# A change to a kernel

A Trainium2 kernel in raw Bass. Each change is traced through the code before it is run; then its result is given, and at the end why.

## The inputs

From the reference program:

~~~python
D_MODEL = 1024
BATCH = 1
SEQ = 256
DEPTH = 2
N_MEM = 256
D_FF = 2816
EPS = 1e-6
GLA_HEADS = 4
GLA_DK = D_MODEL // 2 // GLA_HEADS
GLA_DV = D_MODEL // GLA_HEADS
GLA_GATE_RANK = 16
GLA_GATE_TAU = 16.0
GLA_CHUNK = 64
MLA_HEADS = 8
MLA_Q_RANK = 384
MLA_KV_RANK = 256
MLA_NOPE = 128
MLA_ROPE = 64
MLA_DV = 128
ROPE_BASE = 10000.0
Q_BLOCK = 128
MEM_HEADS = 4
MEM_DH = 128
MEM_Q_WIDTH = MEM_HEADS * MEM_DH
MIX_WIDTH = D_MODEL + MEM_Q_WIDTH
GLA_WIDTHS = (GLA_HEADS * GLA_DK, GLA_HEADS * GLA_DK, GLA_HEADS * GLA_DV,
              GLA_GATE_RANK, GLA_HEADS * GLA_DV, MEM_Q_WIDTH)
GLA_IN = sum(GLA_WIDTHS)
GLA_SPLITS = tuple(int(c) for c in np.cumsum(GLA_WIDTHS)[:-1])
MLA_WIDTHS = (MLA_Q_RANK, MLA_KV_RANK, MLA_ROPE, MEM_Q_WIDTH)
MLA_IN = sum(MLA_WIDTHS)
MLA_SPLITS = tuple(int(c) for c in np.cumsum(MLA_WIDTHS)[:-1])
N_GLA = (DEPTH + 1) // 2
N_MLA = DEPTH // 2
RET_HEADS = 4
RET_QK_DIM = 128
RET_V_DIM = 256
MLSTM_HEADS = 4
MLSTM_QK_DIM = 128
def setup_inputs(seed=0):
    out = dict(first_inputs(seed))
    for name, value in second_inputs(seed + 1).items():
        if name != "x":
            out[name + "_2"] = value
    return out
def setup_inputs(seed=0):
    import zlib
    import numpy as np
    out = dict(_drawn_inputs(seed))
    spreads = {}
    factors = {'ffn1_norm': 3.849,
     'ffn2_norm': 5.106,
     'mix_norm': 2.693,
     'mem_norm': 8.0,
     'memq_norm': 8.0,
     'memk_norm': 8.0,
     'gla_b_alpha': 2.801,
     'gla_out_norm': 5.767,
     'mla_q_norm': 8.0,
     'mla_kv_norm': 8.0,
     'mla_qn_norm': 8.0,
     'mla_qr_norm': 8.0,
     'mla_kn_norm': 8.0,
     'mla_kr_norm': 8.0,
     'b_merge_2': 8.0,
     'conv_b_2': 8.0,
     'ret_norm_g_2': 26.29,
     'mlstm_norm_g_2': 190.991}
    for name, (base, spread) in spreads.items():
        noise = np.random.default_rng([zlib.crc32(name.encode()), seed]).standard_normal(out[name].shape)
        drawn = base * np.exp(spread * noise) if base else spread * noise
        out[name] = __import__('jax').numpy.asarray(drawn.astype(out[name].dtype))
    for name, factor in factors.items():
        out[name] = (out[name] * factor).astype(out[name].dtype)
    return out
~~~

## The kernel

This version passes the check below. Parts that the changes do not touch are left out, as marked.

~~~python
from contextlib import ExitStack
import numpy as np
import concourse.bass as bass
from concourse import mybir
F32 = mybir.dt.float32
F32R = mybir.dt.float32r
BF16 = mybir.dt.bfloat16
U32 = mybir.dt.uint32
ACT = mybir.ActivationFunctionType
ALU = mybir.AluOpType
AX_X = mybir.AxisListType.X
P = 128
T = 256
D = 1024
DT = D // P
FF = 2816
FPAIRS = FF // 256
SLOT = 2048
RING = 3
WARM = 12
PIECES = 4
PEEL = 2
HEADS = 4
# ... lines 24 to 46 left out
B2 = _n[0]
# ... lines 48 to 53 left out
PARAMS = {}
# ... lines 55 to 75 left out
NCONST = max(o + w for o, w in CONSTS.values())
SECOND = ("ret_decay", "ml_mask", "cos_r", "sin_r")
def steps(*names):
    at = {name: i + 1 for i, name in enumerate(names)}
    return lambda name, n=0: n * len(names) + at[name]
def build(nc, d_slots, d_x, d_mem, d_params, d_params2, d_consts, d_lngb, d_out):
    with ExitStack() as ctx:
# ... lines 83 to 86 left out
        raw = sb("raw", [P, RING, SLOT])
        whi = sb("whi", [P, RING, SLOT], F32R)
# ... lines 89 to 91 left out
        in_hi = sb("in_hi", [P, 12, T], F32R)
        in_lo = sb("in_lo", [P, 12, T], F32R)
# ... lines 94 to 96 left out
        consts = sb("consts", [P, NCONST])
        ws_at = -(-nc.sbuf_base // 32) * 32
        ws = sb("ws", [P, 9 * 2048])
        first_w = nc.alloc_sbuf_tensor_at("first_w", [P, 4, SLOT], F32R, offset=ws_at + 10240 * 4)
        vr_hi = nc.alloc_sbuf_tensor_at("vr_hi", [P, 2, 1024], F32R, offset=ws_at + 12288 * 4)
        vr_lo = nc.alloc_sbuf_tensor_at("vr_lo", [P, 2, 1024], F32R, offset=ws_at + 8192 * 4)
        pr_hi = nc.alloc_sbuf_tensor_at("pr_hi", [P, 4, 384], F32R, offset=ws_at + 6144 * 4)
        pr_lo = nc.alloc_sbuf_tensor_at("pr_lo", [P, 4, 384], F32R, offset=ws_at + 14336 * 4)
        vl_hi = nc.alloc_sbuf_tensor_at("vl_hi", [P, 2, 1024], F32R, offset=ws_at + 14336 * 4)
        vl_lo = nc.alloc_sbuf_tensor_at("vl_lo", [P, 2, 1024], F32R, offset=ws_at + 4096 * 4)
        pl_hi = nc.alloc_sbuf_tensor_at("pl_hi", [P, 4, 384], F32R, offset=ws_at + 8192 * 4)
        pl_lo = nc.alloc_sbuf_tensor_at("pl_lo", [P, 4, 384], F32R, offset=ws_at + 0)
# ... lines 109 to 113 left out
        ps = ctx.enter_context(nc.psum_tensor("ps", [P, 8, 512], F32))
        def const(name):
            o, w = CONSTS[name]
            return consts[:, o:o + w]
        def par(name, i=0):
            o, _ = PARAMS[name]
# ... lines 120 to 149 left out
        hi_ready, lo_ready, slot_used = sem("hi_ready"), sem("lo_ready"), sem("slot_used")
        consts_set = sem("consts_set")
        evicted = sem("evicted")
# ... lines 153 to 156 left out
        piece_full = [[sem(f"piece{c}_{i}") for i in range(PIECES - 1)] + [raw_full[c]] for c in range(3)]
# ... lines 158 to 175 left out
        ret_act, ret_dve, ret_pe = sem("ret_act"), sem("ret_dve"), sem("ret_pe")
        ml_act, ml_dve, ml_pe = sem("ml_act"), sem("ml_dve"), sem("ml_pe")
# ... lines 178 to 183 left out
        v_low, p_high, p_low, one_set = sem("v_low"), sem("p_high"), sem("p_low"), sem("one_set")
# ... lines 185 to 195 left out
        def act_hi(act, c, r=0):
            j = c % RING
            act.wait_ge(raw_full[j], 16 * (c // RING + 1) + 16 * r)
            if c >= RING or not isinstance(r, int):
                act.wait_ge(slot_used, c - 2 + 3 * r)
            act.activation(whi[:, j], raw[:, j], ACT.Copy).then_inc(hi_ready, 1)
        def dve_lo(dve, c, r=0):
# ... lines 203 to 208 stand in the diff
            w = slice(i * PIECE, (i + 1) * PIECE)
            act.activation(whi[:, c, w], raw[:, c, w], ACT.Copy).then_inc(hi_ready if i == PIECES - 1 else piece_hi, 1)
        def dve_piece_lo(dve, c, i):
            if i == PIECES - 1:
                dve.wait_ge(hi_ready, c + 1)
            else:
                dve.wait_ge(piece_hi, (PIECES - 1) * c + i + 1)
            w = slice(i * PIECE, (i + 1) * PIECE)
            dve.tensor_tensor(wlo[:, c, w], raw[:, c, w], whi[:, c, w].bitcast(F32), ALU.subtract)\
                .then_inc(lo_ready if i == PIECES - 1 else piece_lo, 1)
        def pe_piece(pe, c, k):
            i, part = divmod(k, DT // PIECES)
            if part == 0:
                if i == PIECES - 1:
                    pe.wait_ge(lo_ready, c + 1)
                else:
                    pe.wait_ge(piece_lo, (PIECES - 1) * c + i + 1)
        def pe_weight(pe, out, j, o, hi, lo, start, stop, n=P):
            pe.matmul(out, whi[:, j, o:o + n], hi, start=start, stop=False, skip_group_check=True)
            pe.matmul(out, whi[:, j, o:o + n], lo, start=False, stop=False, skip_group_check=True)
            return pe.matmul(out, wlo[:, j, o:o + n], hi, start=False, stop=stop, skip_group_check=True)
        def pe_pair(pe, out, j, at=range(DT)):
            for m in range(2):
                for k in range(DT):
                    last = pe_weight(pe, out[:, m * T:(m + 1) * T], j, k * 256 + m * P, in_hi[:, at[k]], in_lo[:, at[k]],
# ... lines 234 to 281 left out
        def pe_acc_slot(pe, j, hi, lo, first=False):
# ... lines 283 to 287 left out
        def act_split(act, src, hi):
            act.activation(hi, src, ACT.Copy).then_inc(split_hi, 1)
        def dve_split(dve, n, src, hi, lo):
            dve.wait_ge(split_hi, n + 1)
            dve.tensor_tensor(lo, src, hi.bitcast(F32), ALU.subtract).then_inc(split_lo, 1)
        RA = steps("log", "factor")
        def act_rms_square(act, src, squares):
            act.activation(squares, src, ACT.Square).then_inc(rms_sq, 1)
        def act_rms_factor(act, n, sums, factor, dim, exact=False):
            act.wait_ge(rms_pe, n + 1)
            act.activation(factor, sums, ACT.Ln, scale=1.0 / dim, bias=eps[:, 0:1]).then_inc(rms_act, 1)
            if exact:
                act_log_exp(act)
            act.wait_ge(rms_act, RA("log", n))
# ... lines 302 to 313 left out
        def pool_squares(pool, n, ready, src, sq, step, done):
            first = n * (SQUARE_STEPS - 1)
            for i in range(4):
# ... lines 317 to 320 left out
                if i:
                    pool.wait_ge(step, first + 2 * i)
                    pool.tensor_tensor(sq[:, 0:2], sq[:, 0:2], v, ALU.add).then_inc(done if i == 3 else step, 1)
# ... lines 324 to 336 left out
        def ffn_banks(f):
            up0, sums = (3, 6) if is_first(f) else (6, 3)
# ... lines 339 to 341 left out
        def pe_ffn(pe, f, c, r3, parts=None, between=None):
            fb = f * FPAIRS
            up0_ps, ffn_sums = ffn_banks(f)
            def gate(i, s, i3, out):
                pe.wait_ge(lo_ready, c + s + 1 + 3 * r3 + 3 * i3)
                pe.wait_ge(ffn_silu, fb + i)
                pe_pair(pe, out, (c + s) % RING).then_inc(slot_used, 1)
            def up(i, s, i3, out):
                pe.wait_ge(lo_ready, c + s + 1 + 3 * r3 + 3 * i3)
                pe.wait_ge(ffn_mul, fb + i)
                pe_pair(pe, out, (c + s) % RING).then_inc(slot_used, 1)
            def down(i, s, i3, hi, lo, first=False):
                pe.wait_ge(lo_ready, c + s + 1 + 3 * r3 + 3 * i3)
                pe.wait_ge(ffn_hl, fb + i + 1)
                pe_acc_slot(pe, (c + s) % RING, lambda kk: hi[:, kk], lambda kk: lo[:, kk], first).then_inc(slot_used, 1)
# ... lines 357 to 362 left out
            else:
                hi_part, lo_part = parts or (lambda k: pe.wait_ge(fin_hi, DT * f + k + 1),
                                             lambda k: pe.wait_ge(fin_lo, DT * f + k + 1))
                pe.wait_ge(lo_ready, c + 2 + 3 * r3)
# ... lines 367 to 389 left out
            pe.wait_ge(lo_ready, c + FFN_SLOTS + 3 * r3)
# ... lines 391 to 397 left out
        def act_first_hi(act, c, u):
            j = c % RING
            act.wait_ge(raw_full[j], 16 * (c // RING + 1))
            act.activation(first_hi(u), raw[:, j], ACT.Copy).then_inc(hi_ready, 1)
        def dve_first_lo(dve, c, u):
            j = c % RING
            dve.wait_ge(hi_ready, c + 1)
            dve.tensor_tensor(first_lo(u), raw[:, j], first_hi(u).bitcast(F32), ALU.subtract).then_inc(lo_ready, 1)
# ... lines 406 to 413 left out
        def act_tok_hi(act, m, t):
            for h in range(2):
                act.wait_ge(y_turned, 4 * m + 2 * t + h + 1)
                src = turn_bank(m, t, h).rearrange("p (a b) -> p a b", a=4)
                act.activation(in_hi[:, 4 * h:4 * h + 4, t * P:(t + 1) * P], src, ACT.Copy).then_inc(tok_hi, 1)
        def dve_tok_lo(dve, m, t):
            for h in range(2):
# ... lines 421 to 423 left out
                dve.tensor_tensor(in_lo[:, k, a], src, in_hi[:, k, a].bitcast(F32), ALU.subtract).then_inc(tok_lo, 1)
# ... lines 425 to 437 left out
        def pe_first_pair(pe, outs, m, c, half):
            for t in range(2):
                a, o = slice(t * P, (t + 1) * P), outs[t]
                for g in range(2):
                    w_hi, w_lo = first_hi(g), first_lo(g)
                    if t == 0:
                        pe.wait_ge(lo_ready, c + g + 1)
# ... lines 445 to 459 left out
        def pe_down_part(pe, j, hi, lo, t, h, first=False):
# ... lines 461 to 562 left out
        def act_ffn(act, f, c, r3, normed, after_first=None, then=None):
# ... lines 564 to 626 left out
        def dve_ffn(dve, f, c, r3, normed, before_last=None, then=None):
# ... lines 628 to 683 left out
        def dve_add(dve, i, slots, scale, then=None):
            for k in range(DT):
# ... lines 686 to 689 left out
                dve.scalar_tensor_tensor(x[:, k], acc[:, k], scale, x[:, k], ALU.mult, ALU.add).then_inc(x_done, 1)
# ... lines 691 to 694 left out
        AP_, AD, AA = steps("scores", "turned", "out"), steps("max", "neg", "recip", "probs"), steps("exp", "copied")
# ... lines 696 to 734 left out
        def dve_att_max(dve, n, b, probs):
            row_max, neg_max, _, _ = att_rows(n)
            src = att_ps(n, b)
            dve.wait_ge(att_pe[n], AP_("scores"))
            if n in ATT_MLA:
                dve.tensor_tensor(att_view(n, probs), src, bcast(const("causal"), ATT_HEADS[n]), ALU.add).then_inc(att_masked, 1)
# ... lines 741 to 747 left out
        def act_att_exp(act, n, b, probs):
            _, neg_max, row_sum, _ = att_rows(n)
# ... lines 750 to 757 left out
        def dve_att_scale(dve, n, probs):
            _, _, row_sum, row_rec = att_rows(n)
            dve.wait_ge(att_act[n], AA("exp"))
# ... lines 761 to 766 left out
        def act_att_turned(act, n, b, probs_t):
            act.wait_ge(att_pe[n], AP_("turned"))
            act.activation(att_view(n, probs_t), att_ps(n, b), ACT.Copy).then_inc(att_act[n], 1)
# ... lines 770 to 774 left out
        def pe_out_part(pe, c, i, at, kk, ms):
            j = (c + i) % RING
            if kk == 0:
                pe.wait_ge(lo_ready, c + i + 1)
# ... lines 779 to 782 left out
        def pe_out_last(pe, c, at):
            i = WOUT_SLOTS - 1
            pe.wait_ge(lo_ready, c + i + 1)
            pe_acc_last(pe, (c + i) % RING, lambda kk: in_hi[:, at[2 * i + kk]], lambda kk: in_lo[:, at[2 * i + kk]])
        def pe_out(pe, c, i, at):
            pe.wait_ge(lo_ready, c + i + 1)
# ... lines 789 to 793 left out
        def pe_head_norm(pe, n, sq, sums=head_sums, mat=None, squares=None):
# ... lines 795 to 801 left out
        MIX_AT = (8, 9, 10, 11, 0, 1, 2, 3)
# ... lines 803 to 821 left out
        def act_mem_hi(act, n):
            act.wait_ge(mem_normed, n + 1)
            act.activation(mem_hi, mem_y, ACT.Copy).then_inc(mem_hi_ready, 1)
# ... lines 825 to 830 left out
        def dve_mem_lo(dve, n):
            dve.wait_ge(mem_hi_ready, n + 1)
            dve.tensor_tensor(mem_lo, mem_y, mem_hi.bitcast(F32), ALU.subtract).then_inc(mem_lo_ready, 1)
        def pe_mem(pe, c, n, e):
            pe.wait_ge(mem_lo_ready, n + 1)
            for s in range(4):
                pe.wait_ge(lo_ready, c + s + 1)
# ... lines 838 to 845 left out
        def act_mem(act, c, n, e):
            def evict(s):
# ... lines 848 to 852 left out
                if s < 2:
                    act.activation(flat(mem_k[:, 2 * s:2 * s + 2]), src, ACT.Copy).then_inc(evicted, 1)
                else:
                    act.activation(mem_v[:, s - 2], src, ACT.Copy).then_inc(evicted, 1)
# ... lines 857 to 877 left out
        def pool_mix_squares(pool, n):
            pool.wait_ge(mix_sq, 4 * n + 1)
            for i in range(1, 4):
# ... lines 881 to 883 left out
                pool.tensor_tensor(sq_main[:, 0:2], sq_main[:, 0:2], sq_main[:, 2 * i:2 * i + 2], ALU.add)\
                    .then_inc(mix_step if i < 3 else rms_sq, 1)
        def dve_mem(dve, c, n):
            dve_lo(dve, c + 2)
            dve_lo(dve, c + 3)
            dve.wait_ge(rms_act, RA("factor", RMS_MIX[n]))
            for k in range(DT):
# ... lines 891 to 897 stand in the diff
        def pe_mix_tile(pe, n, k):
            if k in (0, 4, 6):
                pe.wait_ge(split_lo, SPLIT_MIX[n] + {0: 1, 4: 2, 6: 3}[k])
        RMS_MIX, RMS_MEMK, RMS_MEMQ, RMS_KV, RMS_CQ = (0, 3), (1, 4), (2, 5), 6, 7
        RMS_CHUNK = 8
# ... lines 903 to 908 left out
        GA = steps("low", "abs", "exp", "log", "en", "e", "e_last", "e_b", "decay")
        GD = steps("z", "min", "scan", "d_ref", "qe", "ke", "d_last", "k1", "qi", "k2", "k3a", "k3b",
                   "k2b", "masked", "scores", "gated0", "gated1")
        GP = steps("z", "scores", "out")
# ... lines 913 to 918 left out
        g_k2, g_k3 = view(8192, HEADS, P), view(8704, HEADS, P)
        g_sc = view(0, HEADS, 384)
# ... lines 921 to 928 left out
        z_ps = banks(0, 2, HEADS, T)
        w_alpha = const("w_alpha")
# ... lines 931 to 941 left out
        def pe_gla(pe):
            c = L0_IN
            def run(a, b):
                for s in range(a, b):
                    pe.wait_ge(lo_ready, c + s + 1)
                    pe.wait_ge(evicted, E_IN[0] + s - 3)
                    pe_pair(pe, ps[:, 4 + (E_IN[0] + s - 1) % 3, :], (c + s) % RING, MIX_AT).then_inc(slot_used, 1)
            def wide(a, g):
                pe.wait_ge(lo_ready, c + a + g + 1)
                pe_wide(pe, [ps[:, 4 + (E_IN[0] + a + t - 1) % 3, :] for t in range(2)], (c + a + g) % RING, g,
                        E_IN[0] + a - 3, MIX_AT)
# ... lines 953 to 959 stand in the diff
            run(S_QK, S_QK + 1)
            pe.wait_ge(gla_act, GA("low"))
            pe.wait_ge(rms_act, RA("log", RMS_MEMK[0]))
            for h in range(HEADS):
                last = pe.matmul(z_ps[:, h], w_alpha[:, h * P:(h + 1) * P], g_low,
                                 start=True, stop=True, skip_group_check=True)
            last.then_inc(gla_pe, 1)
            run(S_QK + 1, S_V)
# ... lines 968 to 973 left out
            pe.wait_ge(rms_act, RA("log", RMS_MEMQ[0]))
            pe.wait_ge(gla_dve, GD("k2b"))
            for h in range(HEADS):
# ... lines 977 to 989 left out
            pe.wait_ge(gla_dve, GD("scores"))
# ... lines 991 to 999 left out
            def turn_out(g):
                pe.wait_ge(gla_dve, GD(f"gated{g}"))
# ... lines 1002 to 1030 left out
        def act_gla(act):
# ... lines 1032 to 1034 left out
            def copy(s, out, func=ACT.Copy):
                act_hi(act, c + s + 2)
                used(s)
                src = ps[:, 4 + (E_IN[0] + s - 1) % 3, :]
                act.activation(out, src if len(out.shape) == 2 else pair(src), func).then_inc(evicted, 1)
# ... lines 1040 to 1048 left out
            act.activation(g_low, ps[:, 7, 0:T], ACT.Copy).then_inc(gla_act, 1)
# ... lines 1050 to 1054 left out
            act.wait_ge(gla_act, GA("abs"))
            act.activation(g_t0, g_t0, ACT.Exp, scale=-1.0).then_inc(gla_act, 1)
            act_log(act)
            act.wait_ge(gla_act, GA("exp"))
# ... lines 1059 to 1064 left out
            act.wait_ge(gla_act, GA("en"))
# ... lines 1066 to 1115 left out
        def dve_gla(dve):
            def lo(s):
                dve_lo(dve, L0_IN + s + 2)
# ... lines 1119 to 1127 left out
            dve.wait_ge(gla_act, GA("log"))
            dve.scalar_tensor_tensor(g_z, g_z, 0.0, g_t0, ALU.min, ALU.subtract).then_inc(gla_dve, 1)
            dve.wait_ge(gla_dve, GD("min"))
            dve.tensor_tensor_scan(g_b, const("chunk_scan"), g_z, 0.0, ALU.mult, ALU.add).then_inc(gla_dve, 1)
            dve.wait_ge(gla_dve, GD("scan"))
            dve.tensor_tensor(chunks(g_t0), chunks(g_b), last_of(g_b, GLA_C // 2 - 1), ALU.subtract).then_inc(gla_dve, 1)
# ... lines 1134 to 1140 left out
            dve.tensor_tensor(chunks(g_t0), last_of(g_b, GLA_C - 1), chunks(g_b), ALU.subtract).then_inc(gla_dve, 1)
# ... lines 1142 to 1148 left out
            dve.wait_ge(gla_act, GA("decay"))
# ... lines 1150 to 1168 left out
            dve.wait_ge(gla_pe, GP("scores"))
# ... lines 1170 to 1196 left out
            def gated(t, pair_):
# ... lines 1198 to 1267 left out
        def pe_mla(pe):
            c = L1_IN
            def run(a, b):
                for s in range(a, b):
                    pe.wait_ge(lo_ready, c + s + 1)
                    pe.wait_ge(evicted, E_IN[1] + s - 2)
                    pe_pair(pe, ps[:, 4 + (E_IN[1] + s) % 3, :], (c + s) % RING, MIX_AT).then_inc(slot_used, 1)
# ... lines 1275 to 1281 left out
            def latent_sums(out, group):
                k0, n, _, dim = group
# ... lines 1284 to 1320 left out
            def sums(i):
# ... lines 1322 to 1329 left out
            def scores(n):
# ... lines 1331 to 1390 left out
            pe.wait_ge(rms_act, RA("log", RMS_CHUNK))
# ... lines 1392 to 1416 left out
        def act_mla(act):
            c = L1_IN
            def copy(s):
                act.wait_ge(slot_used, c + s + 1)
                act.activation(flat(m_in[:, 2 * s:2 * s + 2]), ps[:, 4 + (E_IN[1] + s) % 3, :], ACT.Copy).then_inc(evicted, 1)
# ... lines 1422 to 1428 left out
            def keep(i):
                act.wait_ge(tok_turned, TOK.index(i) + 1)
                act.activation(CHUNKS[i][0], chunk_sums(i), ACT.Copy, scale=par(CHUNKS[i][1])).then_inc(tok_kept, 1)
            def value(t):
                wait_chunk(act, 5 + t)
                act.activation(m_v[:, t], chunk_ps(5 + t), ACT.Copy).then_inc(mla_act, 1)
            def square(i):
# ... lines 1436 to 1438 left out
                else:
                    act.wait_ge(mla_dve, MD(f"copy{i}"))
                    src = CHUNKS[i][0]
                act.activation(m_sq[i % 2], src, ACT.Square).then_inc(mla_sq, 1)
            def exp(n):
                act_att_exp(act, n, pair_bank(n), pair_probs(n)[0])
            def turned(n):
# ... lines 1446 to 1448 left out
            def latent_factor(n, groups):
# ... lines 1450 to 1453 left out
                act.wait_ge(rms_act, RA("log", n))
# ... lines 1455 to 1519 left out
        def dve_mla(dve):
            c = L1_IN
            c = L1_UP
            def copy(i):
                wait_chunk(dve, i)
                dve.tensor_copy(CHUNKS[i][0], chunk_ps(i)).then_inc(mla_dve, 1)
# ... lines 1526 to 1567 left out
            dve.tensor_tensor(m_kr_t, kv_sums, const("sin_m"), ALU.mult).then_inc(mla_dve, 1)
            latents(RMS_CQ, ((2, CQ),))
            dve_split(dve, SPLIT_LAT + 1, m_lat[:, 3:6], in_hi[:, 6:9], in_lo[:, 6:9])
            dve.tensor_tensor(m_kr, m_kr, const("cos_m"), ALU.mult).then_inc(mla_dve, 1)
# ... lines 1572 to 1592 left out
            dve.tensor_tensor(m_qr_t, banks(0, 2, 4, T), bcast(const("sin_m"), 4), ALU.mult).then_inc(mla_dve, 1)
            scale_tok(4)
            dve.tensor_tensor(m_qr, m_qr, bcast(const("cos_m"), 4), ALU.mult).then_inc(mla_dve, 1)
            dve.wait_ge(mla_dve, MD("qr_c"))
            dve.tensor_tensor(m_qr, m_qr, m_qr_t, ALU.add).then_inc(mla_dve, 1)
# ... lines 1598 to 1610 left out
        r_qk, r_g, l_qk, l_og = view(0, 8, T), view(2048, 2, 1024), view(4096, 8, T), view(6144, 2, 1024)
        gate_a, gate_b = view(8192, 8, T), view(10240, 8, T)
        scores2 = view(16384, HEADS, 384)
        r_swap = view(16384, 8, T)
        rows = sb("rows", [36, 5, T])
        ROW_I, ROW_F, ROW_B, ROW_M, ROW_E = range(5)
        ROW_A = ROW_I
# ... lines 1618 to 1631 stand in the diff
                pe.matmul(o, p_hi[:, h, w], v_lo[:, tk, v], start=False, stop=False, skip_group_check=True)
                if sums is not None:
                    pe.matmul(sums(t, h), p_hi[:, h, w], one_r[:, :], start=first, stop=False, skip_group_check=True)
                last = pe.matmul(o, p_lo[:, h, w], v_hi[:, tk, v], start=False, stop=done, skip_group_check=True)
                if sums is not None:
# ... lines 1637 to 1642 stand in the diff
            return last
        hn_parts = sb("hn_parts", [P, 8, 6])
        hn_mv = sb("hn_mv", [P, 8, 2])
        hn_v, hn_scale, hn_bias, l_rd = (sb(f"hn_{name}", [P, 8]) for name in ("v", "scale", "bias", "rd"))
        def dve_head_stats(dve, n, rd=None):
            for t in range(2):
                for h in range(HEADS):
# ... lines 1650 to 1711 left out
        def dve_ln_add(dve, l, i, v, new, t, part):
            dve.scalar_tensor_tensor(v, v, DEEP_ALPHA, new, ALU.mult, ALU.add).then_inc(ln_sum, 1)
            dve.wait_ge(ln_sum, LN_SUMS * l + i)
            dve.bn_stats(ln_parts6[:, t, 6 * part:6 * part + 6], v).then_inc(ln_stats, 1)
# ... lines 1716 to 1721 left out
        def dve_ln_tok(dve, l, which, t, stats, parts):
# ... lines 1723 to 1727 left out
            g, b = gains[which][:, 0], gains[which][:, 1]
            for h in range(2):
                v = x_tok[:, t, h]
                dve.scalar_tensor_tensor(v, v, ln_mv[:, t, 0:1], g[:, h], ALU.subtract, ALU.mult).then_inc(ln_centred, 1)
            dve.wait_ge(ln_rstd, q + 1)
            for h in range(2):
# ... lines 1734 to 1747 stand in the diff
        den_ps = ps[:, 7, 272:288].rearrange("p (g c) -> p g c", c=2)
        den = den_ps[:, :, 0]
        V_PAIRS, V_LAYER = (0, 1, 6, 7, 12, 13, 14, 15), 8
        XD = steps("ret0", "ret1", "ret2", "ret3", *(f"{s}{i}" for i in range(4) for s in ("ml", "mix")))
        RET_AT, ML_AT = (8, 9, 10, 11, 0, 1, 2, 3), (4, 5, 6, 7, 8, 9, 10, 11)
        S_RV0, S_RQK, S_GATES, S_RV2, S_MQK, S_MV, S_RG, S_MO, S_GA, S_GB = 0, 2, 6, 7, 9, 13, 17, 21, 25, 29
        def pair2(s):
            return s - (s > S_GATES)
        def bank2(s):
            return ps[:, 4 + (E_B2 + pair2(s)) % 3, :]
        def dve_entry(dve, t, h):
# ... lines 1759 to 1761 left out
            dve.scalar_tensor_tensor(v, ps[:, 2 * t + h, :], 0.5, v, ALU.mult, ALU.add).then_inc(y_done, 1)
# ... lines 1763 to 1765 left out
        def layer2_pe(pe, l):
# ... lines 1767 to 1772 left out
            def run(a, b):
                for s in range(a, b):
                    pe.wait_ge(lo_ready, B2 + s + 1 + 3 * r3)
                    pe.wait_ge(evicted, E_B2 + pair2(s) - 2 + er)
                    low_read(pair2(s))
                    pe_pair(pe, bank2(s), (B2 + s) % RING).then_inc(slot_used, 1)
            def wide(a, g):
                pe.wait_ge(lo_ready, B2 + a + g + 1 + 3 * r3)
                pe_wide(pe, (bank2(a), bank2(a + 1)), (B2 + a + g) % RING, g, E_B2 + pair2(a) - 2 + er,
                        low=lambda t: low_read(pair2(a) + t))
            n = 2 * l
            pe.wait_ge(evicted, E_B2 + er - 1)
            pe_first_pair(pe, (bank2(S_RV0), bank2(S_RV0 + 1)), 2 * l, B2 + 3 * r3, True)
# ... lines 1786 to 1801 stand in the diff
                    o = 256 + 8 * i + 4 * t
# ... lines 1803 to 1809 stand in the diff
            pe.wait_ge(hn_done, n + 1)
            wide(S_RG, 0)
# ... lines 1812 to 1824 stand in the diff
            run(S_GA, S_GB + 2)
            pe.wait_ge(ret_dve, TD("gated", l))
            pe.wait_ge(hn_done, n + 2)
            pe_head_turn(pe, n, r_o)
            run(S_GB + 2, B2_RET - B2)
            def proj(c, bank, at, ready):
                for i in range(4):
                    pe.wait_ge(lo_ready, c + i + 1 + 3 * r3)
# ... lines 1833 to 1845 left out
            for i in proj(B2_RET, 0, RET_AT, parts({0: 1, 4: 2, 6: 3})):
                if i == 0:
                    pe.wait_ge(evicted, E_B2 + PAIRS2 + er)
                    pe.wait_ge(ml_dve, LD("gated", l))
# ... lines 1850 to 1855 left out
            pe.wait_ge(lo_ready, c + 1)
# ... lines 1857 to 1866 left out
            def out_tile(i, t, pause=None, then=None):
                pe.wait_ge(lo_ready, c + i + 1)
# ... lines 1869 to 1878 left out
        def layer2_act(act, l):
# ... lines 1880 to 1885 left out
            def used(s):
                act.wait_ge(slot_used, B2 + s + 1 + 3 * r3)
            def hi(s):
                act_hi(act, B2 + s + 2, r3)
            def evict(s, out):
                used(s)
                act.activation(out, pair(bank2(s)), ACT.Copy).then_inc(evicted, 1)
            def copy(s, out):
                hi(s)
                evict(s, out)
            def copy_turned(s):
# ... lines 1897 to 1901 left out
                act.activation(r_swap[64:128, p], pair(bank2(s))[0:64], ACT.Copy).then_inc(evicted, 1)
# ... lines 1903 to 1908 left out
            def conv_silu(g):
                act.wait_ge(ml_dve, LD(f"conv{g}_3", l))
                for m in (2 * g, 2 * g + 1):
                    last = act.activation(l_c[:, m], l_c[:, m], ACT.Silu, bias=par2(l, "conv_b", m))
                last.then_inc(ml_act, 1)
            def wide(s, q, t, out, func=ACT.Copy):
# ... lines 1915 to 1920 left out
            hi(0)
# ... lines 1922 to 1925 left out
            wide(S_RV0, 0, 0, vr_hi)
            hi(S_RV0 + 1)
            wide(S_RV0, 0, 1, vr_hi)
            for i in range(4):
                copy_turned(S_RQK + i)
            hi(S_GATES)
            used(S_GATES)
# ... lines 1933 to 1939 stand in the diff
            act.wait_ge(ml_act, LA("exp", l))
            act.activation(rows[0:4, ROW_E], rows[0:4, ROW_E], ACT.Ln, bias=1.0).then_inc(ml_act, 1)
            hi(S_RV2)
            act.wait_ge(ml_dve, LD("nm", l))
            act.activation(rows[0:4, ROW_E], rows[0:4, ROW_B], ACT.Exp).then_inc(ml_act, 1)
            hi(S_RV2 + 1)
# ... lines 1946 to 1957 stand in the diff
            act_head_r(act, n)
            hi(S_MV)
            act_head_norm(act, n, r_o)
            hi(S_MV + 1)
            wide(S_MV, 2, 0, vl_hi)
            wide(S_MV, 2, 1, vl_hi)
            hi(S_MV + 2)
            conv_silu(0)
            hi(S_MV + 3)
            conv_silu(1)
            wide(S_MV + 2, 3, 0, vl_hi)
            wide(S_MV + 2, 3, 1, vl_hi)
            conv_silu(2)
            conv_silu(3)
            act.wait_ge(ml_dve, LD("x", l))
            act.activation(scores2, scores2, ACT.Exp, scale=-1.0).then_inc(ml_act, 1)
            for i in range(4):
                s, out, func = (S_RG, S_RG + 2, S_MO, S_MO + 2)[i], (r_g, l_og)[i // 2], (ACT.Silu, ACT.Sigmoid)[i // 2]
                hi(s)
# ... lines 1977 to 1984 stand in the diff
            act_log_exp(act)
            act_head_r(act, n + 1)
            hi(S_GA + 1)
            act_head_norm(act, n + 1, l_o)
            merge_gate(S_GA + 1, gate_a, 1)
            for i in range(2, 4):
                hi(S_GA + i)
                merge_gate(S_GA + i, gate_a, i)
            for i in range(3):
                hi(S_GB + i)
                merge_gate(S_GB + i, gate_b, i)
            act_head_hi(act, n, ret_gain, 0, 4, 8)
            hi(S_GB + 3)
# ... lines 1998 to 2036 left out
        def layer2_dve(dve, l):
# ... lines 2038 to 2041 left out
            def lo(s):
                dve_lo(dve, B2 + s + 2, r3)
            def turn(p):
                v, w = r_qk[:, 2 * p:2 * p + 2], r_swap[:, 2 * p:2 * p + 2]
                dve.wait_ge(evicted, E_B2 + pair2(S_RQK) + p + 1 + er)
                dve.tensor_tensor(v, v, bcast(const("cos_r"), 2), ALU.mult).then_inc(ret_dve, 1)
                dve.tensor_tensor(w, w, bcast(const("sin_r"), 2), ALU.mult).then_inc(ret_dve, 1)
                dve.wait_ge(ret_dve, TD(f"sin{p}", l))
                dve.tensor_tensor(v, v, w, ALU.add).then_inc(ret_dve, 1)
            def conv(g):
                dve.wait_ge(evicted, E_B2 + pair2(S_MQK) + g + 1 + er)
                for d in range(4):
                    if d:
                        dve.wait_ge(ml_dve, LD(f"conv{g}_{d - 1}", l))
                    for m in (2 * g, 2 * g + 1):
                        w = par2(l, "conv_w", 8 * (3 - d) + m)
                        if d == 0:
                            last = dve.tensor_scalar(l_c[:, m], l_qk[:, m], w, None, ALU.mult)
                        else:
                            last = dve.scalar_tensor_tensor(l_c[:, m, d:T], l_qk[:, m, 0:T - d], w, l_c[:, m, d:T],
                                                            ALU.mult, ALU.add)
                    last.then_inc(ml_dve, 1)
# ... lines 2064 to 2072 left out
                dve_ln2_add(dve, l - 1, 1, 0)
                dve_tok_lo(dve, 2 * l, 0)
                dve_ln2_add(dve, l - 1, 1, 1)
                dve_ln_tok(dve, l - 1, 1, 1, 12, 2)
            def value_lo(s, q, t, hi_, lo_):
                w = slice(512 * (q % 2), 512 * (q % 2) + 512)
# ... lines 2079 to 2095 stand in the diff
            dve.wait_ge(ml_dve, LD("logf", l))
            dve.tensor_tensor_scan(rows[0:4, ROW_B], ones_row, rows[0:4, ROW_F], 0.0,
                                   ALU.mult, ALU.add).then_inc(ml_dve, 1)
            dve.wait_ge(ml_dve, LD("b", l))
            dve.tensor_tensor(rows[0:4, ROW_A], rows[0:4, ROW_I], rows[0:4, ROW_B], ALU.subtract).then_inc(ml_dve, 1)
            dve.wait_ge(ml_dve, LD("a", l))
            dve.tensor_tensor_scan(rows[0:4, ROW_M], rows[0:4, ROW_A], rows[0:4, ROW_A], 0.0, ALU.max, ALU.max)\
                .then_inc(ml_dve, 1)
            dve.wait_ge(ml_dve, LD("m", l))
            dve.scalar_tensor_tensor(rows[0:4, ROW_B], rows[0:4, ROW_B], -1.0, rows[0:4, ROW_M], ALU.mult, ALU.subtract)\
                .then_inc(ml_dve, 1)
            lo(7)
# ... lines 2108 to 2118 stand in the diff
            conv(1)
            lo(12)
            dve.wait_ge(ret_pe, TP("out", l))
            dve_head_stats(dve, n)
            lo(13)
# ... lines 2124 to 2134 stand in the diff
            dve.wait_ge(ml_act, LA("aT", l))
            mask = const("ml_mask")
            for h in range(HEADS):
                dve.scalar_tensor_tensor(scores2[:, h, 0:P], m_all[:, h, P:T], a_t[:, 4 + h:5 + h], mask[:, 0:P],
                                         ALU.subtract, ALU.max)
                last = dve.scalar_tensor_tensor(scores2[:, h, P:384], m_all[:, h, :], a_t[:, h:h + 1], mask[:, P:384],
                                                ALU.subtract, ALU.max)
            last.then_inc(ml_dve, 1)
            lo(17)
# ... lines 2144 to 2153 stand in the diff
            dve.wait_ge(ret_dve, TD("gated", l))
            lo(22)
            lo(23)
            dve.wait_ge(ml_pe, LP_("out", l))
            dve.scalar_tensor_tensor(l_rd[:, :], den, -1.0, e_t, ALU.mult, ALU.max).then_inc(ml_dve, 1)
            dve.wait_ge(ml_dve, LD("neg_den", l))
            dve.tensor_tensor(l_rd[:, :], den, l_rd[:, :], ALU.max).then_inc(ml_dve, 1)
            dve.wait_ge(ml_dve, LD("denom", l))
            dve.reciprocal(l_rd[:, :], l_rd[:, :]).then_inc(ml_dve, 1)
            dve.wait_ge(ml_dve, LD("recip", l))
# ... lines 2164 to 2171 left out
            dve.tensor_tensor(l_o, l_o, l_og, ALU.mult).then_inc(ml_dve, 1)
# ... lines 2173 to 2183 left out
            def mix(i):
# ... lines 2185 to 2189 left out
                dve.tensor_tensor(v, v, w, ALU.add).then_inc(mix_dve, 1)
# ... lines 2191 to 2250 left out
        def layer2_pool(pool, l):
            sp = SPLIT_B2 + l * SPLITS2
            pool.wait_ge(ml_dve, LD("m", l))
            pool.dma_start(m_dram[l], rows[0:4, ROW_M, :]).then_inc(m_stored, 16)
            pool.wait_ge(m_stored, 16 * (l + 1))
            pool.dma_start(m_all, m_dram[l].rearrange("h t -> (h t)").unsqueeze(0).to_broadcast([P, HEADS * T])
                           .rearrange("p (h t) -> p h t", h=HEADS)).then_inc(m_loaded, 16)
            pool.wait_ge(ml_dve, LD("gated", l))
# ... lines 2259 to 2273 left out
        def _(sp):
            sp.dma_start(params[:, :], d_params).then_inc(loaded, 16)
            for c in range(3):
                for i in range(PIECES):
                    w = slice(i * PIECE, (i + 1) * PIECE)
                    sp.dma_start(raw[:, c, w], d_slots[c][:, w]).then_inc(piece_full[c][i], 16)
# ... lines 2280 to 2283 left out
            for j in range(RING):
                sp.wait_ge(lo_ready, 1 + j)
                sp.dma_start(raw[:, j], d_slots[RING + j]).then_inc(raw_full[j], 16)
            sp.dma_start(consts[:, P:], d_consts[0][:, P:]).then_inc(consts_loaded, 16)
            sp.dma_start(params2[:, :], d_params2).then_inc(consts_loaded, 16)
            with sp.Fori(2, SLOTS // RING) as i:
                for j in range(RING):
                    sp.wait_ge(lo_ready, 3 * i + (j - 2))
# ... lines 2292 to 2303 left out
        def _(pool):
# ... lines 2305 to 2315 left out
            pool.dma_start(consts[:, NCOMMON:], d_consts[1, :, NCOMMON:]).then_inc(consts2_loaded, 16)
# ... lines 2317 to 2319 left out
        def _(act):
            def act_x_tok(e):
                e.wait_ge(x_turned, 1)
                e.activation(x[:, :, :].rearrange("p a b -> p (a b)"), banks(0, 4, 2048), ACT.Copy).then_inc(x_tok_set, 1)
# ... lines 2324 to 2345 left out
            act.activation(one_r[:, :], ones[:, 0:2], ACT.Copy).then_inc(one_set, 1)
# ... lines 2347 to 2351 left out
        def _(dve):
# ... lines 2353 to 2387 left out
        def _(pe):
# ... lines 2389 to 2439 left out
    before = (i[:, None] <= i[None]).astype(f)
# ... lines 2441 to 2464 left out
def kernel(**inputs):
# ... lines 2466 to 2469 left out
    for n in range(2):
        slots += _ffn(a["ffn1_w_gate"][n], a["ffn1_w_up"][n], a["ffn1_w_down"][n])
        slots += _pairs(a["mem_w_kv"][n][:, :512]) + _wides(a["mem_w_kv"][n][:, 512:])
        if n == 0:
            w = a["gla_w_in"][0]
            q, k, v, low, r, qm = np.split(w, (512, 1024, 2048, 2064, 3088), axis=1)
            low = np.concatenate([low, np.zeros((1024, 240), np.float32)], axis=1)
# ... lines 2477 to 2520 left out
        b_if[32:36, 0] = a["b_if_2"][n][4:]
        of = {"b_merge": "b_merge_2", "conv_w": "conv_w_2", "conv_b": "conv_b_2", "ret_g": "ret_norm_g_2",
              "ml_g": "mlstm_norm_g_2"}
        params2 += [_columns(a[of[name]][n].reshape(-1)) for name in of] + [b_if]
    params2 = np.concatenate(params2, axis=1)
# ... lines 2526 to 2531 stand in the diff
              "params": np.ascontiguousarray(params), "params2": np.ascontiguousarray(params2), "consts": consts,
              "lngb": lngb}
    nc = bacc.Bacc("TRN2", target_bir_lowering=False, num_devices=1)
    args = [nc.dram_tensor(f"in_{k}", v.shape, F32, kind="ExternalInput").ap() for k, v in arrays.items()]
    args.append(nc.dram_tensor("y", (T, D), F32, kind="ExternalOutput").ap())
# ... lines 2537 to 2539 left out
~~~

## The check

Each version is built for the chip and then run in the instruction-level simulator with its race detector on. The run must end, and the outputs must be finite and agree with the reference within bounds. A version can fail by a data race, a semaphore race, a deadlock, NaN or inf, wrong values, a read of memory that it has not written, or a refusal by the build. The simulator fills memory that was never written with NaN and refuses most reads of bytes that still belong to an earlier tile. The race detector takes semaphore waits and drains, with what follows from them, as order. Queue order serves between TensorE's matmuls and transposes, except in the row-tile case below; on another engine it does not order a compute instruction's write after an earlier compute instruction's read, whatever the distance. It also counts as data races, when nothing orders them, two engines on one PSUM bank and 32-partition quadrant, reads included; two matmuls from different row tiles of one tiling mode into one bank and quadrant; and two Pool instructions in which different Q7 cores both read or both write the same 16 partitions, the cores being counted from each operand's start partition. A wait on an engine's compute instruction covers its earlier compute instructions. Most reads of SBUF or PSUM bytes last written under another tensor's name are refused, padding included.

## Change 1, to the kernel above

~~~diff
--- before.py
+++ after.py
@@ -203,6 +203,15 @@
             j = c % RING
             dve.wait_ge(hi_ready, c + 1 + 3 * r)
             dve.tensor_tensor(wlo[:, j], raw[:, j], whi[:, j].bitcast(F32), ALU.subtract).then_inc(lo_ready, 1)
+        def dve_narrow_lo(dve, c, n, at, r=0):
+            j = c % RING
+            hi, full = (v[:, j].rearrange("p (k w) -> p k w", w=256) for v in (whi, raw))
+            dve.wait_ge(hi_ready, c + 1 + 3 * r)
+            dve.tensor_tensor(hi[:, :, at:at + n], full[:, :, 0:n], hi[:, :, 0:n].bitcast(F32), ALU.subtract).then_inc(lo_ready, 1)
+        def pe_narrow(pe, j, k, at):
+            w = whi[:, j, k * 256:k * 256 + P]
+            pe.matmul(ps[:, 7, 0:T], w, in_hi[:, at], start=(k == 0), stop=False, skip_group_check=True)
+            return pe.matmul(ps[:, 7, 0:T], w, in_lo[:, at], start=False, stop=(k == DT - 1), skip_group_check=True)
         PIECE = SLOT // PIECES
         def act_piece_hi(act, c, i):
             act.wait_ge(piece_full[c][i], 16)
@@ -891,7 +900,10 @@
                 last = dve.scalar_tensor_tensor(y_main[:, k], x[:, k], par(f"mix_norm{n}", k), stat[:, :], ALU.mult, ALU.mult)
             last.then_inc(rms_dve, 1)
             dve_split(dve, SPLIT_MIX[n], y_main[:, 0:4], in_hi[:, 8:12], in_lo[:, 8:12])
-            dve_lo(dve, c + 4)
+            if n == 0:
+                dve_narrow_lo(dve, c + 4, 16, 32)
+            else:
+                dve_lo(dve, c + 4)
             dve_lo(dve, c + 5)
             dve_split(dve, SPLIT_MIX[n] + 1, y_main[:, 4:6], in_hi[:, 0:2], in_lo[:, 0:2])
             dve_split(dve, SPLIT_MIX[n] + 2, y_main[:, 6:8], in_hi[:, 2:4], in_lo[:, 2:4])
@@ -953,7 +965,7 @@
             pe.wait_ge(lo_ready, c + 1)
             for k in range(DT):
                 pe_mix_tile(pe, 0, k)
-                last = pe_weight(pe, ps[:, 7, 0:T], c % RING, k * 256, in_hi[:, MIX_AT[k]], in_lo[:, MIX_AT[k]], k == 0, k == DT - 1)
+                last = pe_narrow(pe, c % RING, k, MIX_AT[k])
             last.then_inc(slot_used, 1)
             pe.wait_ge(consts_loaded, 32)
             pe_head_norm(pe, RMS_MEMK[0], memk_sq)
@@ -1618,14 +1630,15 @@
         m_all = view(10240, HEADS, T)
         m_dram = nc.dram_tensor("m_rows", (LAYERS, HEADS, T), F32, kind="Internal").ap()
         ones_row = ones[0:4, 0:1].to_broadcast([4, T])
-        def pe_scores2(pe, q, k):
+        def pe_scores2(pe, q, k, done):
             for h in range(HEADS):
                 pe.matmul(ps[:, h, 0:P], k[:, h, P:T], q[:, h, P:T], start=True, stop=True, skip_group_check=True)
                 last = pe.matmul(ps[:, h, P:384], k[:, h, 0:P], q[:, h, :], start=True, stop=True, skip_group_check=True)
-            return last
+                if h % 2:
+                    last.then_inc(done, 1)
         def head_out(t, h):
             return ps[:, 2 * t + h // 2, (h % 2) * 256:(h % 2 + 1) * 256]
-        def pe_values2(pe, p_hi, p_lo, v_hi, v_lo, sums=None):
+        def pe_values2(pe, low, p_hi, p_lo, v_hi, v_lo, sums=None):
             def both(t, h, k, first, done, tk):
                 o, w, v = head_out(t, h), slice(k * P, (k + 1) * P), slice(h * 256, (h + 1) * 256)
                 pe.matmul(o, p_hi[:, h, w], v_hi[:, tk, v], start=first, stop=False, skip_group_check=True)
@@ -1637,6 +1650,8 @@
                     last = pe.matmul(sums(t, h), p_lo[:, h, w], one_r[:, :], start=False, stop=done, skip_group_check=True)
                 return last
             for h in range(HEADS):
+                if h % 2 == 0:
+                    pe.wait_ge(p_low, low + h // 2 + 1)
                 both(0, h, 1, True, True, 0)
                 both(1, h, 2, True, False, 0)
                 last = both(1, h, 0, False, True, 1)
@@ -1734,14 +1749,14 @@
                 v = x_tok[:, t, h]
                 dve.wait_ge(ln_centred, 2 * q + h + 1)
                 dve.scalar_tensor_tensor(v, v, ln_r[:, t:t + 1], b[:, h], ALU.mult, ALU.add).then_inc(y_done, 1)
-        TD = steps(*(f"{s}{p}" for p in range(4) for s in ("cos", "sin", "turned")), "scores", "gated")
-        TP = steps("scores", "out")
+        TD = steps(*(f"{s}{p}" for p in range(4) for s in ("cos", "sin", "turned")), "scores0", "scores1", "gated")
+        TP = steps("scores0", "scores1", "out")
         r_q, r_k = r_qk[:, 0:4], r_qk[:, 4:8]
         r_o = view(12288, 2, 1024)
-        LA = steps("i", "f", "abs", "exp", "log", "en", "aT", "conv0", "conv1", "conv2", "conv3", "decays")
-        LD = steps("logf", "b", "a", "m", "nm", *(f"conv{g}_{d}" for g in range(4) for d in range(4)), "x", "scores",
+        LA = steps("i", "f", "i_low", "f_low", "abs", "exp", "log", "en", "aT", "conv0", "conv1", "conv2", "conv3", "decays")
+        LD = steps("i_sum", "f_sum", "logf", "b", "a", "m", "nm", *(f"conv{g}_{d}" for g in range(4) for d in range(4)), "x", "scores0", "scores1",
                    "neg_den", "denom", "recip", "gated")
-        LP_ = steps("aT", "scores", "out")
+        LP_ = steps("aT", "scores0", "scores1", "out")
         l_c, l_o = r_qk, r_g
         l_q, l_k = l_c[:, 0:4], l_c[:, 4:8]
         a_t, e_t = small[:, 48:56], small[:, 56:64]
@@ -1786,16 +1801,15 @@
             run(S_RQK, S_GATES)
             pe.wait_ge(lo_ready, B2 + S_GATES + 1 + 3 * r3)
             for k in range(DT):
-                last = pe_weight(pe, ps[:, 7, 0:T], (B2 + S_GATES) % RING, k * 256, in_hi[:, k], in_lo[:, k], k == 0, k == DT - 1)
+                last = pe_narrow(pe, (B2 + S_GATES) % RING, k, k)
             last.then_inc(slot_used, 1)
             wide(S_RV2, 0)
             wide(S_RV2, 1)
             pe.wait_ge(ret_dve, TD("turned3", l))
-            pe_scores2(pe, r_q, r_k).then_inc(ret_pe, 1)
-            run(S_MQK, S_MQK + 2)
-            pe.wait_ge(p_low, 2 * l + 1)
+            pe_scores2(pe, r_q, r_k, ret_pe)
+            run(S_MQK, S_MQK + 1)
             pe.wait_ge(v_low, V_LAYER * l + 4)
-            pe_values2(pe, pr_hi, pr_lo, vr_hi, vr_lo).then_inc(ret_pe, 1)
+            pe_values2(pe, 4 * l, pr_hi, pr_lo, vr_hi, vr_lo).then_inc(ret_pe, 1)
             pe.wait_ge(ml_act, LA("en", l))
             for i, row in enumerate((ROW_A, ROW_E)):
                 for t in range(2):
@@ -1803,7 +1817,7 @@
                     last = pe.matmul(ps[:, 7, o:o + 4], rows[0:4, row, t * P:(t + 1) * P], ident[0:4, 0:4],
                                      start=True, stop=True, skip_group_check=True)
             last.then_inc(ml_pe, 1)
-            run(S_MQK + 2, S_MV)
+            run(S_MQK + 1, S_MV)
             for s in (S_MV, S_MV + 2):
                 wide(s, 0)
                 wide(s, 1)
@@ -1812,13 +1826,12 @@
             wide(S_RG, 1)
             wide(S_RG + 2, 0)
             pe.wait_ge(ml_act, LA("decays", l))
-            pe_scores2(pe, l_q, l_k).then_inc(ml_pe, 1)
+            pe_scores2(pe, l_q, l_k, ml_pe)
             wide(S_RG + 2, 1)
             wide(S_MO, 0)
-            pe.wait_ge(p_low, 2 * l + 2)
             pe.wait_ge(v_low, V_LAYER * (l + 1))
             pe.wait_ge(one_set, 1)
-            pe_values2(pe, pl_hi, pl_lo, vl_hi, vl_lo, lambda t, h: den_ps[:, 4 * t + h]).then_inc(ml_pe, 1)
+            pe_values2(pe, 4 * l + 2, pl_hi, pl_lo, vl_hi, vl_lo, lambda t, h: den_ps[:, 4 * t + h]).then_inc(ml_pe, 1)
             wide(S_MO, 1)
             wide(S_MO + 2, 0)
             wide(S_MO + 2, 1)
@@ -1933,7 +1946,9 @@
             b_if = par2(l, "b_if")
             act.activation(rows[0:4, ROW_I], ps[0:4, 7, 0:T], ACT.Identity, bias=b_if[0:4]).then_inc(ml_act, 1)
             act.activation(rows[0:4, ROW_F], ps[32:36, 7, 0:T], ACT.Identity, bias=b_if[32:36]).then_inc(ml_act, 1)
-            act.wait_ge(ml_act, LA("f", l))
+            act.activation(rows[0:4, ROW_B], ps[64:68, 7, 0:T], ACT.Copy).then_inc(ml_act, 1)
+            act.activation(rows[0:4, ROW_M], ps[96:100, 7, 0:T], ACT.Copy).then_inc(ml_act, 1)
+            act.wait_ge(ml_dve, LD("f_sum", l))
             act.activation(rows[0:4, ROW_E], rows[0:4, ROW_F], ACT.Abs).then_inc(ml_act, 1)
             act.wait_ge(ml_act, LA("abs", l))
             act.activation(rows[0:4, ROW_E], rows[0:4, ROW_E], ACT.Exp, scale=-1.0).then_inc(ml_act, 1)
@@ -1946,12 +1961,13 @@
             wide(S_RV2, 1, 0, vr_hi)
             wide(S_RV2, 1, 1, vr_hi)
             hi(S_MQK)
-            act.wait_ge(ret_dve, TD("scores", l))
-            act.activation(pr_hi[:, :, :], scores2, ACT.Copy).then_inc(p_high, 1)
+            for i in range(2):
+                act.wait_ge(ret_dve, TD(f"scores{i}", l))
+                act.activation(pr_hi[:, 2 * i:2 * i + 2], scores2[:, 2 * i:2 * i + 2], ACT.Copy).then_inc(p_high, 1)
             evict(S_MQK, l_qk[:, 0:2])
-            copy(S_MQK + 1, l_qk[:, 2:4])
             act.wait_ge(ml_pe, LP_("aT", l))
             act.activation(small[:, 48:64], ps[:, 7, 256:272], ACT.Copy).then_inc(ml_act, 1)
+            copy(S_MQK + 1, l_qk[:, 2:4])
             copy(S_MQK + 2, l_qk[:, 4:6])
             copy(S_MQK + 3, l_qk[:, 6:8])
             act_log_exp(act)
@@ -1977,8 +1993,10 @@
                 hi(s + 1)
                 wide(s, 4 + i, 0, out, func)
                 if i == 1:
-                    act.wait_ge(ml_dve, LD("scores", l))
-                    act.activation(pl_hi[:, :, :], scores2, ACT.Copy).then_inc(p_high, 1)
+                    for part in range(2):
+                        w = slice(2 * part, 2 * part + 2)
+                        act.wait_ge(ml_dve, LD(f"scores{part}", l))
+                        act.activation(pl_hi[:, w], scores2[:, w], ACT.Copy).then_inc(p_high, 1)
                 wide(s, 4 + i, 1, out, func)
             hi(S_GA)
             merge_gate(S_GA, gate_a, 0)
@@ -2079,17 +2097,25 @@
                 dve.wait_ge(evicted, E_B2 + pair2(s) + t + 1 + er)
                 dve.tensor_tensor(lo_[:, t, w], bank2(s + t), hi_[:, t, w].bitcast(F32), ALU.subtract).then_inc(v_low, 1)
             def probs_lo(i, hi_, lo_):
-                dve.wait_ge(p_high, 2 * l + i + 1)
-                dve.tensor_tensor(lo_[:, :, :], scores2, hi_[:, :, :].bitcast(F32), ALU.subtract).then_inc(p_low, 1)
+                for part in range(2):
+                    w = slice(2 * part, 2 * part + 2)
+                    dve.wait_ge(p_high, 4 * l + 2 * i + part + 1)
+                    dve.tensor_tensor(lo_[:, w], scores2[:, w], hi_[:, w].bitcast(F32), ALU.subtract).then_inc(p_low, 1)
             dve_tok_lo(dve, 2 * l, 1)
             lo(0)
             value_lo(S_RV0, 0, 0, vr_hi, vr_lo)
             lo(1)
             value_lo(S_RV0, 0, 1, vr_hi, vr_lo)
             for p in range(4):
-                lo(2 + p)
+                if 2 + p + 2 == S_GATES:
+                    dve_narrow_lo(dve, B2 + S_GATES, 36, 64, r3)
+                else:
+                    lo(2 + p)
                 turn(p)
             lo(6)
+            dve.wait_ge(ml_act, LA("f_low", l))
+            dve.tensor_tensor(rows[0:4, ROW_I], rows[0:4, ROW_I], rows[0:4, ROW_B], ALU.add).then_inc(ml_dve, 1)
+            dve.tensor_tensor(rows[0:4, ROW_F], rows[0:4, ROW_F], rows[0:4, ROW_M], ALU.add).then_inc(ml_dve, 1)
             dve.wait_ge(ml_act, LA("log", l))
             dve.scalar_tensor_tensor(rows[0:4, ROW_F], rows[0:4, ROW_F], 0.0, rows[0:4, ROW_E], ALU.min, ALU.subtract)\
                 .then_inc(ml_dve, 1)
@@ -2108,11 +2134,13 @@
             lo(8)
             value_lo(S_RV2, 1, 0, vr_hi, vr_lo)
             value_lo(S_RV2, 1, 1, vr_hi, vr_lo)
-            dve.wait_ge(ret_pe, TP("scores", l))
-            dve.tensor_tensor(scores2, ps[:, 0:4, 0:384], const("ret_decay").rearrange("p (h c) -> p h c", h=HEADS), ALU.mult)\
-                .then_inc(ret_dve, 1)
+            decay = const("ret_decay").rearrange("p (h c) -> p h c", h=HEADS)
+            for i in range(2):
+                w = slice(2 * i, 2 * i + 2)
+                dve.wait_ge(ret_pe, TP(f"scores{i}", l))
+                dve.tensor_tensor(scores2[:, w], ps[:, w, 0:384], decay[:, w], ALU.mult).then_inc(ret_dve, 1)
+            probs_lo(0, pr_hi, pr_lo)
             lo(9)
-            probs_lo(0, pr_hi, pr_lo)
             lo(10)
             conv(0)
             lo(11)
@@ -2124,11 +2152,13 @@
             dve_head_shift(dve, n)
             conv(2)
             lo(14)
-            conv(3)
+            dve.wait_ge(ml_dve, LD("conv2_3", l))
             value_lo(S_MV, 2, 0, vl_hi, vl_lo)
             value_lo(S_MV, 2, 1, vl_hi, vl_lo)
+            conv(3)
             lo(15)
             lo(16)
+            dve.wait_ge(ml_dve, LD("conv3_3", l))
             value_lo(S_MV + 2, 3, 0, vl_hi, vl_lo)
             value_lo(S_MV + 2, 3, 1, vl_hi, vl_lo)
             dve.wait_ge(m_loaded, 16 * (l + 1))
@@ -2144,10 +2174,13 @@
             lo(18)
             lo(19)
             lo(20)
-            dve.wait_ge(ml_pe, LP_("scores", l))
-            dve.scalar_tensor_tensor(scores2, ps[:, 0:4, 0:384], 128 ** -0.5, scores2, ALU.mult, ALU.mult).then_inc(ml_dve, 1)
+            for i in range(2):
+                w = slice(2 * i, 2 * i + 2)
+                dve.wait_ge(ml_pe, LP_(f"scores{i}", l))
+                dve.scalar_tensor_tensor(scores2[:, w], ps[:, w, 0:384], 128 ** -0.5, scores2[:, w], ALU.mult, ALU.mult)\
+                    .then_inc(ml_dve, 1)
+            probs_lo(1, pl_hi, pl_lo)
             lo(21)
-            probs_lo(1, pl_hi, pl_lo)
             dve.wait_ge(evicted, E_B2 + pair2(S_MO) + er)
             dve.wait_ge(hn_done, n + 1)
             dve.tensor_tensor(r_o, r_o, r_g, ALU.mult).then_inc(ret_dve, 1)
@@ -2526,6 +2559,7 @@
     consts = _constants()
     o, w = CONSTS["w_alpha"]
     consts[0, 0:16, o:o + w] = a["gla_w_alpha"][0]
+    consts[0, 32:48, o:o + w] = a["gla_w_alpha"][0]
     lngb = [np.concatenate([a[f"ln{i}_g_2"][n], a[f"ln{i}_b_2"][n]]) for n in range(2) for i in (1, 2)]
     lngb = np.ascontiguousarray(np.broadcast_to(np.stack(lngb)[:, None], (4, 128, 2048)))
     arrays = {"slots": np.stack(slots), "x_t": np.ascontiguousarray(a["x"][0].T), "mem_t": np.ascontiguousarray(a["mem"][0].T),
~~~

### Trace

**1. Inventory.**
- Helpers: `dve_narrow_lo` puts a weight residue into spare columns of `whi`. `pe_narrow` makes two matmuls per k into bank 7 and uses no `wlo`.
- `dve_mem`: for n == 0, slot c+4 uses (16, 32). `pe_gla` uses `pe_narrow`.
- `pe_scores2` increments after h = 1 and h = 3. `pe_values2` waits on `p_low` at h = 0 and h = 2.
- Step tables: TD, TP, LA, LD, LP_ grow.
- `layer2_pe`: narrow gates, split scores, retention values one slot earlier, `p_low` bases 4l and 4l+2.
- `layer2_act`: ROW_B and ROW_M get the low halves, Abs waits for `f_sum`, `pr_hi` and `pl_hi` go in halves, the aT copy moves up.
- `layer2_dve`: row sums, narrow gates, halves, `probs_lo` moves up, `conv(3)` goes behind the first `value_lo` pair.
- Host: `consts[0, 32:48]` repeats alpha.

**2. Narrow slot, arithmetic.** For n = 16, at = 32, each k block of 256 has columns 0:16 = w_hi. DVE writes raw − hi into 32:48. Source and destination columns are disjoint. The 240 padding columns are zero, so nothing useful is overwritten. `pe_narrow` takes columns 0:128, so PSUM rows 0:16 hold w_hi·x and rows 32:48 hold w_lo·x, with both halves of x. `g_low` copies all 128 rows, and z contracts with `w_alpha`, whose rows 32:48 now repeat rows 0:16. The sum is complete. start is set at k = 0 only, stop at k = 7 on the second matmul.

**3. Narrow gates.** With n = 36, at = 64, i (0:4) goes to 64:68 and f (32:36) goes to 96:100. ACT reads `ps[64:68, 7]` and `ps[96:100, 7]`, both at quadrant starts. Those are the right rows. The bias is added once, by the Identity calls.

**4. Is the right slot narrowed?** `lo(s)` is slot B2+s+2. The test `2 + p + 2 == S_GATES` holds at p = 2, where `lo(4)` was slot B2+6 = B2+S_GATES. In `dve_mem` the memory slots are c..c+3 (`for s in range(4)`), so c+4 is `L0_IN`, the one `pe_gla` awaits with `lo_ready` c+1. The `lo_ready` count stays one per slot.

**5. Does the DVE write into `whi` race?** ACT writes `whi[:, j]` after `slot_used` c-2 and increments `hi_ready`; DVE waits for c+1 and then writes. PE waits for `lo_ready`. ACT's next write of that ring place waits for this slot's `slot_used`. A full chain exists. The unwritten `wlo[:, j]` has no reader for this slot. SP refills raw after `lo_ready`, which DVE raises after reading raw. The output is F32R like the split outputs, and all operands are in SBUF with the same partitions.

**6. Row buffers.** ACT gives i, f, i_low, f_low: counts 1 to 4 of 14. DVE waits for f_low, then I += B, F += M, then waits for "log". ACT's Abs waits for `f_sum`, so the removed "f" wait has a stronger replacement. "log" follows Abs and Exp, so DVE's later read of ROW_F is covered back to `f_sum`. The scan into ROW_B follows the "logf" wait, past the read by `i_sum`; the scan into ROW_M follows "a".
Can ACT in layer 1 overwrite ROW_M while layer 0's store still reads it? Pool waits for `m_stored`, loads `m_all`, DVE waits for `m_loaded` before "x", and ACT waits for "x". Ordered. ACT's layer-0 read of ROW_B gives "en", PE waits for it, and ACT waits for "aT". Ordered too.

**7. Cycle at `f_sum`?** DVE passes `lo(6)` first, needing slot B2+8's `hi_ready`; ACT issues `hi(S_GATES)`, that very slot, before `used(S_GATES)`. `turn(3)` needs an eviction ACT has made. Both engines advance.
Bank 7's next PE write, the aT matmuls, waits for "en", behind both new copies.

**8. Table order.** LD: i_sum 1, f_sum 2, logf 3, b, a, m, nm to 7, conv 8..23, x 24, scores0 25, scores1 26, then four more. DVE issues in that order: conv(3) still precedes x. TP and LP_ get two score increments each. TD has 12 + 2 + 1. ACT's aT stays before conv0.

**9. Retention halves.** PE fills banks 0, 1 and then increments; DVE reads `ps[:, 0:2, 0:384]` while PE writes banks 2, 3. No shared bank. `head_out(1, 0)` is bank 2, however, and PE starts h = 0 on `p_low` 4l+1, only the first half. Has DVE read bank 2 by then? Both score loops precede `probs_lo`, so part 0's `p_low` comes after DVE's scores1 read. A wait on that instruction covers the earlier one. Bank 3 and bank 1 follow likewise.
DVE's part i reads `scores2[:, w]` after `p_high` 4l+i+1, which ACT raised after scores{i}. That is a semaphore wait, one of the cures the Trainium skill's VectorE page names for a same-engine read-after-write.

**10. mLSTM halves and aliases.** `pl_lo` is words 0..1536, over l_q and l_k (0..2048), read by `pe_scores2`. Part 0 would overwrite heads PE still needs if it ran after scores0 only. The DVE loop takes scores1 first, after PE's h = 3, so all of l_c has been read. `pl_hi` (8192) goes over `vr_lo`, whose last reader was the retention values, before scores0. Counts: `p_high` and `p_low` 4l+3, 4l+4; PE waits `low + h // 2 + 1` with low = 4l+2, the same numbers. For l = 1: 5, 6, 7, 8.

**11. Earlier values and aT.** PE: slot 9 (needs `lo(7)`), values, aT, slots 10..12. Values need `p_low`, DVE needs `p_high`, and ACT copies after `hi(S_MQK)` (slot 11, needs slots to 8 used). Then ACT evicts slot 9 and waits for aT; PE's values and aT need nothing later from ACT. Slot 10 has `lo(8)`; slot 11 has `lo(9)`, whose high half is ready. No cycle.

**12. `conv(3)` behind `value_lo`.** `vl_lo` is at 4096, exactly l_qk. With q = 2 the slice is 0:512, so t = 0 writes words 0..512 (m = 0, 1) and t = 1 writes 1024..1536 (m = 4, 5). `conv(3)` reads m = 6, 7, words 1536..2048, untouched. Readers of 4 and 5 are closed by the wait for conv2_3. With q = 3 the writes go to m = 2, 3 and 6, 7, behind the wait for conv3_3. Names stay clean, since the bytes conv(3) reads were last written through l_qk.
Progress: these `value_lo` calls need ACT's `wide(S_MV)`, thus PE slots 13 and 14, given by `lo(11)` and `lo(12)`, and `hi(S_MV + 1)` (slot 16), which needs only slot 13 used. None needs conv(3).

**13. ACT at `pl_hi`.** It waits for scores0 and scores1. PE issues those after slot 19 and "decays"; DVE passes `lo(20)` = slot 22, which `hi(20)` already made. `probs_lo(1)` now precedes `lo(21)`, whose high half ACT makes after `pl_hi`: no reverse dependency. PE's `wide(S_MO, 0)` needs pair 18 evicted, done before this wait.

**14. Left out.** The body of ACT's `wide`, `low_read` and `merge_gate` are not printed. A use of `p_low` or `p_high` by old counts there cannot be excluded, but none is seen.

**15. Weighing.** No fault was found. The riskiest new accesses are `value_lo(S_MV, ...)` over l_qk before `conv(3)`, closed by disjoint words and `dve.wait_ge(ml_dve, LD("conv2_3", l))`, and PE's early write of bank 2, closed by DVE's order of both score reads before `probs_lo`. The forecast is a pass, with a remaining risk in a hidden wait.

Verdict before the run: it passes the check (chance of passing: 87 in 100).

### Result

The version passed the check.

## Why change 1 passed

A near version failed with a data race:

~~~text
RaceCondition: Single-core race (core 0)
WRITE(vl_lo_55) without proper synchronization with prior op READ(ws) which is DVE instruction #741, but this WRITE is only synchronized with DVE instructions through #740.
Prior Instruction I-2917 : DVE TensorScalarPtr wait:S[ml_dve]>=22 out=[dt.float32@ws_set+1539:[[18432, 128], [1, 253]]] in=[dt.float32@ws_set+5632:[[18432, 128], [1, 253]], dt.float32@params2_set+22:[[146, 128], [1, 1]], dt.float32@ws_set+1539:[[18432, 128], [1, 253]]] op0=AluOpType.mult reverse0=False op1=AluOpType.add reverse1=False apply_transpose=False is_tensor_scalar_addr=False is_scalar_tensor_tensor=True is_tensor_tensor_scan=False negate_second_output=False 
[cut]
~~~

From that version to this one:

~~~diff
--- before.py
+++ after.py
@@ -2159,4 +2159,5 @@
             lo(15)
             lo(16)
+            dve.wait_ge(ml_dve, LD("conv3_3", l))
             value_lo(S_MV + 2, 3, 0, vl_hi, vl_lo)
             value_lo(S_MV + 2, 3, 1, vl_hi, vl_lo)
~~~

The easiest place to break was the `conv(3)` hunk, which moves the first `value_lo` pair in front of `conv(3)`. `l_qk` starts at word 4096, where `vl_lo` lies. Its tiles 6 and 7 are words 5632 to 6144, which `value_lo(S_MV + 2, 3, 1, ...)` overwrites. The line that keeps order is `dve.wait_ge(ml_dve, LD("conv3_3", l))`, value 23 for l = 0.

The near version lacks only that wait. Its message names I-2917, DVE #741: `ml_dve` >= 22 (conv3_2), output 1539 = 6·256+3, input 5632. That is the last tap on tile 6, and the `vl_lo` write was ordered only through #740.

The deciding rule comes from the stated check: queue order on VectorE does not order a write after an earlier read.

The kernel before the change also had `conv(3)` and then this write, without the wait. Likely `low_read` protected it: pair 15 reuses the bank of pair 12 (15 % 3 = 12 % 3). PE must therefore wait for pair 12's `v_low`, which then came after `conv(3)`, and the `evicted` wait carried that order to DVE. The body of `low_read` is left out. Moving pair 12's `value_lo` ahead removed that cover.

On a chip. No chip run of this version is shown, and a pass in the simulator leaves that open.

The trace in hindsight. Step 12 decided it: it lays the q = 3 writes over tiles 2, 3 and 6, 7 and closes them "behind the wait for conv3_3", the very line whose absence made the near version race. Its tile and word numbers recount correctly. It does not notice that the reordering removed the older, likely protection through pair 12's bank. Step 14 rests on left-out lines (`wide`, `low_read`, `merge_gate`); the pass settles, for the simulator, its doubt about old `p_low` and `p_high` counts there. Steps 9 and 10 close the bank 2 write and the `pl_lo` overlay with the right order of both score reads before `probs_lo`.

To carry over. When a reordering on VectorE moves a semaphore-raising instruction ahead of a reader, check whether a later overwrite of that reader's bytes relied on the moved increment through another engine, and look for a direct wait on the reader.
